# A change to a kernel

A Trainium2 kernel in raw Bass. Each change is traced through the code before it is run; then its result is given, and at the end why.

## The inputs

From the reference program:

~~~python
D_MODEL = 1024
BATCH = 1
SEQ = 1024
DEPTH = 1
CHUNK = 64
HEAD_DIM = 64
EPS = 1e-6
ROPE_THETA = 10000.0
A_HEADS = 4
A_LEFT_CHUNKS = 8
A_BAND = (A_LEFT_CHUNKS + 1) * CHUNK
REL_CLIP = 128
B_HEADS = 4
IDX_HEADS = 4
IDX_DIM = 64
TOPK_MAX = 256
Q_BLOCK = 128
C_WIDTH = 512
C_BLOCKS = 8
C_BLOCK_DIM = C_WIDTH // C_BLOCKS
C_CONV = 4
LRU_C = 8.0
N_BRANCH = 3
A_WIDTH = A_HEADS * HEAD_DIM
B_WIDTH = B_HEADS * HEAD_DIM
MIX_WIDTH = A_WIDTH + B_WIDTH + C_WIDTH
D_FF = -(-8 * D_MODEL // (3 * 256)) * 256
IN_SPLITS = (A_WIDTH, A_WIDTH, A_WIDTH,
             B_WIDTH, B_WIDTH, B_WIDTH,
             IDX_HEADS * IDX_DIM, IDX_DIM, IDX_HEADS,
             C_WIDTH, C_WIDTH,
             N_BRANCH * D_MODEL)
D_IN = sum(IN_SPLITS)
DEPTH_2 = 2
GRID_W = 64
CTX_LEN = 256
NEG = -1e30
ROPE_DIM = 64
A_HEADS_2 = 8
A_KV_HEADS = 2
A_HEAD_DIM = ROPE_DIM
A_WINDOW = 128
B_HEAD_DIM = ROPE_DIM
C_HEADS = 4
C_Q_RANK = 256
C_KV_RANK = 128
C_NOPE_DIM = 128
C_ROPE_DIM = ROPE_DIM
def setup_inputs(seed=0):
    out = dict(first_inputs(seed))
    for name, value in second_inputs(seed + 1).items():
        if name != "x":
            out[name + "_2"] = value
    return out
def setup_inputs(seed=0):
    import zlib
    import numpy as np
    out = dict(_drawn_inputs(seed))
    spreads = {}
    factors = {'g_mix': 4.74,
     'qk_gain_a': 8.0,
     'rel_bias': 8.0,
     'qk_gain_b': 8.0,
     'g_idx_k': 8.0,
     'conv_b': 2.806,
     'lru_ba': 8.0,
     'lru_bx': 8.0,
     'b_gate': 8.0,
     'g_ffn': 3.933,
     'ev_norm_g_2': 8.0,
     'ev_b_ada_2': 3.501,
     'ev_a_sink_2': 8.0,
     'ev_b_lambda_2': 8.0,
     'ev_b_subln_g_2': 8.0,
     'od_norm_g_2': 8.0,
     'od_b_ada_2': 5.267,
     'od_c_q_norm_g_2': 8.0,
     'od_c_kv_norm_g_2': 8.0,
     'od_d_rpb_2': 64.0,
     'final_norm_g_2': 9.018}
    for name, (base, spread) in spreads.items():
        noise = np.random.default_rng([zlib.crc32(name.encode()), seed]).standard_normal(out[name].shape)
        drawn = base * np.exp(spread * noise) if base else spread * noise
        out[name] = jnp.asarray(drawn.astype(out[name].dtype))
    for name, factor in factors.items():
        out[name] = (out[name] * factor).astype(out[name].dtype)
    return out
~~~

## The kernel

This version passes the check below. Parts that the changes do not touch are left out, as marked.

~~~python
import functools
import numpy as np
import concourse.bass as bass
from concourse import mybir
F = mybir.dt.float32
R = mybir.dt.float32r
ACT = mybir.ActivationFunctionType
ALU = mybir.AluOpType
AX = mybir.AxisListType
P = 128
T = 1024
TC = 1280
# ... lines 13 to 20 left out
def weight_tiles():
    tiles = [("ikw", 8, 68), ("iq0", 8, 128), ("iq1", 8, 128)]
# ... lines 23 to 29 stand in the diff
        tiles += [(f"{x[0]}v{x[1]}", 8, 128)]
        if n < 3:
# ... lines 32 to 66 left out
    at, out = 0, {}
# ... lines 68 to 71 left out
VECS = [("g_mix", 8), ("aq_g", 1), ("ak_g", 1), ("bq_g", 1), ("bk_g", 1), ("ik_g", 1), ("conv_w", 16),
        ("conv_b", 4), ("lru_ba", 4), ("lru_bx", 4), ("lam", 4), ("b_gate", 24), ("g_ffn", 8),
# ... lines 74 to 80 stand in the diff
        out[name] = (at, n)
        at += n
# ... lines 83 to 89 left out
class Lane:
# ... lines 91 to 93 left out
    def says(self, signal, key):
        signal.count += signal.by
        if signal.by == 1:
            self.n += 1
            who, n = self.name, self.n
            self.newest = (signal, key)
        else:
            who, n = signal, signal.count
        signal.table[key] = (signal.count, who, n, dict(self.seen))
        return signal.sem, signal.by
    def wait_ge(self, signal, key):
        if key not in signal.known:
            assert not self.e.real, key
            return
        count, who, n, past = signal.known[key]
        if self.seen.get(who, 0) >= n:
            return
        if self.e.real:
            self.e.engine.wait_ge(signal.sem, count)
        for x, m in past.items():
            if self.seen.get(x, 0) < m:
                self.seen[x] = m
        self.seen[who] = n
    def fence(self, at, wait=True):
# ... lines 118 to 122 left out
class Chip:
    def __init__(self, engine=None):
        self.engine, self.real = engine or self, engine is not None
    def count(self, *a, **k):
        return self
    then_inc = matmul = transpose = activation = copy = mul = dma_start = tensor_tensor = tensor_scalar = count
# ... lines 129 to 132 left out
        self.nc, self.at, self.n, self.marks = nc, (nc.sbuf_base + 63) // 64 * 64, 0, []
# ... lines 134 to 146 left out
        self.at = self.marks.pop()
    def over(self, at):
        self.marks.append(self.at)
        self.at = at
        return _Over(self)
class _Over:
    def __init__(self, mem):
        self.mem = mem
    def __enter__(self):
        return self.mem
    def __exit__(self, *a):
        self.mem.at = self.mem.marks.pop()
class Step:
    def __init__(self, kind, **what):
        self.kind = kind
        self.what = {name: list(x) if isinstance(x, list) else x for name, x in what.items()}
    def __getitem__(self, name):
        return self.what.get(name)
# ... lines 165 to 171 stand in the diff
        made = {name: Signal(nc, name) for name in SIGNALS}
        self.all = list(made.values())
        (self.eps, self.lin, self.mean, self.swap, self.tok, self.qk, self.turn, self.pv, self.idx, self.lrum, self.mod, self.peak, self.cross, self.side, self.rows,
# ... lines 175 to 181 stand in the diff
        self.ring = [Signal(nc, f"ring{n}", 16) for n in range(RING)]
        self.out = Signal(nc, "out", 16)
        self.all += self.move + self.gate_store + self.raw + self.ring + [self.out]
    def again(self):
        for s in self.all:
            s.again()
class Plan:
    def __init__(self, nc, S):
        self.nc, self.S, self.steps, self.n = nc, S, [], 0
        self.PS = nc.alloc_psum_tensor("PS", [P, 4096], F)
        self.bank_free = [[] for _ in range(8)]
# ... lines 193 to 199 left out
    def add(self, kind, **what):
        self.steps.append(Step(kind, **what))
    def bank(self, b):
        return self.PS[:, 512 * b:512 * b + 512]
# ... lines 204 to 211 left out
    def move(self, out, in_, after=(), on="pool"):
        n = self.id()
        if on == "act":
            slot = self.gate_stores % GATE_STORES
            self.gate_stores += 1
            signal, before = self.S.gate_store[slot], self.gates_moved[slot]
            self.gates_moved[slot] = (signal, n)
        else:
            slot = self.moves % MOVES
            self.moves += 1
            signal, before = self.S.move[slot], self.moved[slot]
# ... lines 223 to 231 left out
        self.jobs, self.left, self.done = jobs, steps, 0
    def pull(self, n):
        for _ in range(n):
# ... lines 235 to 239 left out
        for _ in self.jobs:
# ... lines 241 to 253 left out
class Attention:
    def __init__(self, p, mem, s_banks, pt_banks, o_banks, fill_banks, E, second=(), two=False, plain=False):
        self.p, self.S = p, p.S
# ... lines 257 to 268 left out
    def use(self, E, free=()):
# ... lines 270 to 331 left out
    def queue(self, u):
# ... lines 333 to 359 left out
        def multiply(g, r, there):
            last = g == len(groups) - 1
            h, l = ([None if x is None else x[:, 256 * i:256 * i + 256] for i in range(2)] for x in (self.pth[r], self.ptl[r]))
            if two:
                rows = [slice(64 * i, 64 * i + 64) for i in range(2)]
# ... lines 365 to 375 left out
            if last:
                out, rows, gate, free = u["evac"]
# ... lines 378 to 389 left out
    def both(self, fronts):
# ... lines 391 to 404 left out
        halves.sort(key=lambda x: (x["t"], x["h"]))
        passes = whole + halves
        first, last, written = {}, {}, {}
# ... lines 408 to 502 left out
class Crossed:
    def __init__(self, p, mem, ring, o_banks, fill_banks, np=4):
        self.p, self.S, self.PS = p, p.S, p.PS
        self.ring, self.o_banks, self.fill_banks = ring, o_banks, fill_banks
        self.P = [mem([P, 2, 512]) for _ in range(np)]
        self.acc = [mem([P, 2, 512]) for _ in range(2)]
        self.scratch = mem([P, 3, 512])
        self.U, self.L, self.G = (self.scratch[:, i, :] for i in range(3))
# ... lines 511 to 513 left out
        self.nr = self.nx = 0
# ... lines 515 to 527 left out
        r, at, free = self.next_ring()
        n = self.p.id()
        parts, ops = [], []
# ... lines 531 to 540 left out
    def tops(self, mm, m, after, m_free, mw=None, mc=None, sinks=(), sink=None, p_=None, ph=None, pl=None):
        r, at, free = self.next_ring()
        n = self.p.id()
        S = self.S
        rows = mm.shape[1]
# ... lines 546 to 553 left out
        r, at, free = self.next_ring()
# ... lines 555 to 565 left out
        for c, w, L, X in masks:
# ... lines 567 to 600 left out
        self.before = [(self.S.lo, ("x", x["n"]))]
    def gather(self, x, q0, qn, values, first, last, after, one=None, extra=None):
# ... lines 603 to 615 left out
        free = [t for b in self.o_banks for t in self.p.bank_free[b]] if first else []
        self.p.add("gather", x=x["n"], lead=lead, sums=sums, there=there, free=free, after=list(after))
        self.last_pv = (self.S.pv, ("x", x["n"]))
    def settle(self, w, gate=None, gate_there=(), y=None, y_free=(), then=None):
# ... lines 620 to 622 left out
        U, L, G = self.U[:, 0:w], self.L[:, 0:w], self.G[:, 0:w]
        parts = [(L, o[1]), (U, o[0])]
# ... lines 625 to 672 left out
def schedule(nc, S, w, vec_d, cst_d, tab_d, xT, ctxT, biasA, biasD, lruw, out):
    W_AT, _ = weight_offsets()
    V_AT, NVEC = offsets(VECS)
    C_AT, NCST = offsets(CONSTS)
    p = Plan(nc, S)
    mem = Memory(nc)
    PS, bank, bank_free, take, move = p.PS, p.bank, p.bank_free, p.take, p.move
# ... lines 680 to 696 left out
    rc, lam_t, nsink, epst = small[:, 0:32], small[:, 32:40], small[:, 40:48], small[:, 48:49]
    mods = {kind: (mem([P, 24, 2]), mem([P, 8, 2])) for kind in ("ev", "od")}
    csil = mem([P, 16])
    def vc(name, i=0, n=1):
        a = V_AT[name][0] + i
        return vec[:, a:a + n]
    def cc(name, r=P, n=None):
        a, m = C_AT[name]
        return cst[0:r, a:a + (n or m)]
    ident = cc("ident")
    p.ident, p.nsink, p.lam_t, p.vc = ident, nsink, lam_t, vc
    order = [x for x in weight_tiles() if x[0][:2] not in ("ea", "oa")]
# ... lines 709 to 711 left out
    parts = {}
    def w_load(upto):
        while st["load"] < min(upto, len(order)):
# ... lines 715 to 718 left out
            p.add("wload", i=i, out=raw[s][:, 0:kt * m], in_=w[at:at + P * kt * m].rearrange("(p c) -> p c", p=P),
                  signal=S.raw[s], free=raw_free[s])
# ... lines 721 to 738 left out
        _, kt, m = order[i]
# ... lines 740 to 750 left out
    def linear_steps(name, rhs, chunks, evac, rows=P, banks=None, ahead=2, ks=None):
# ... lines 752 to 766 left out
        for _ in linear_steps(*args, **kw):
            pass
    def two_sets(jobs, first, then, side, **kw):
        for name, rhs, evac in jobs:
# ... lines 771 to 773 left out
        for _ in steps:
# ... lines 775 to 783 left out
        done = 0
# ... lines 785 to 801 left out
    def split(hi, lo, src, after=()):
# ... lines 803 to 810 left out
        def add(self, c, x, tn, after=()):
            self.flush()
            r = self.rs[c][:, 0:tn]
            n = p.id()
            if c not in self.t:
                p.add("square", n=n, x=x, q=r, r=None, after=list(after))
                self.t[c] = [(S.square, n)]
                return
            i = self.n % len(self.sq)
            self.n += 1
            p.add("square", n=n, x=x, q=self.sq[i][:, 0:tn], r=None, after=list(after) + self.free[i])
            self.behind = n, c, i, r, self.sq[i][:, 0:tn]
# ... lines 823 to 828 left out
    def norm_bufs(ns, nr, nt, pieces=None):
# ... lines 830 to 832 left out
    def roots(b, tiles, after, width=1, eps=True, at_=None):
# ... lines 834 to 838 left out
        p.add("cols", n=n, parts=[(o[:, width * y:width * y + width], terms) for y, terms in enumerate(tiles)],
              after=list(after), free=bank_free[b])
        p.add("root", n=n, rs=d, ps=o, eps=epst[:, 0:1] if eps else None, free=rc_free[s] if at_ is None else [])
        bank_free[b] = [(S.root, n)]
        return n, d, s, width, at_ is None
    def spread(b, of, y0, tn, m=P):
        n, d, s, width, shared = of
        parts = []
# ... lines 847 to 860 left out
        for _ in norm_steps(out_events, *args, **kw):
            pass
        return out_events
    def norm_steps(out_events, src, kt, ones, chunks, g, shift, ready, hi, lo, bufs, sums=None, only=None, own=None):
# ... lines 865 to 877 left out
        def rest_of():
            m, key, how = low.pop(0)
# ... lines 880 to 907 left out
        evac.events = events
# ... lines 909 to 912 left out
    def post(items, bufs, between=None, after=()):
# ... lines 914 to 916 left out
        for w0 in range(0, len(work), deep):
# ... lines 918 to 923 left out
            normed = [c for c in batch if c["gain"] is not None]
# ... lines 925 to 927 left out
                c["of"] = roots(take(), by_tiles(c["x"], c["tn"], heads(c["rows"])), [(S.square, n)], c["rows"] // 64)
# ... lines 929 to 936 left out
            for c in batch:
                if c["swap"]:
                    b = take()
                    o = bank(b)[0:c["rows"], 0:c["tn"]]
                    cos, sin = (tabs[0:c["rows"], i, c["t0"]:c["t0"] + c["tn"]] for i in range(2))
# ... lines 942 to 948 left out
            last = []
# ... lines 950 to 960 left out
        for _ in token_major_steps(z, tiles, parts_, z_events, None, out_t):
# ... lines 962 to 975 left out
    def post_steps(items, bufs, banks, done):
        free = [[] for _ in bufs]
        work = [(it, t0, tn) for it in items for t0, tn in it[1]]
        for w0 in range(0, len(work), len(bufs)):
# ... lines 980 to 983 left out
            normed = [c for c in batch if c["gain"] is not None]
# ... lines 985 to 990 left out
                c["of"] = roots(take(banks), by_tiles(c["x"], c["tn"], heads(P)), [c["sq"]], 2)
# ... lines 992 to 1000 left out
            for c in batch:
                if c["swap"]:
                    b = take(banks)
                    o = bank(b)[:, 0:c["tn"]]
                    cos, sin = (tabs[:, a, c["t0"]:c["t0"] + c["tn"]] for a in range(2))
# ... lines 1006 to 1014 left out
        for n, _ in enumerate(main):
# ... lines 1016 to 1019 left out
    def y_store(j, yt, n, after=()):
        return move(y_d[j][:, 0:n], yt[:, 0:n], after)
    with mem:
        mem([P, 7872])
        low_end = mem.at
        X = mem([P, 8, T])
        bufs = [norm_bufs(2, 1, 3) for _ in CH1]
        ld, blam = mem([P, 64]), mem([P, 256])
    t_c = [move(vec[:, :], vec_d[:, 0:NVEC]), move(cst[:, :], cst_d)]
    t_x = {(k, t0): move(X[:, k, t0:t0 + tn], xT[k][:, t0:t0 + tn]) for t0, tn in CH1 for k in range(8)}
    t_blam = move(blam[:, :], vec_d[:, NVEC:NVEC + 256])
    t_tab = move(tabs[:, :, :], tab_d[0].rearrange("a p t -> p a t"))
    p.add("begin", eps=epst[:, :], after=t_c)
    w_load(NRAW)
    with mem:
# ... lines 1035 to 1060 stand in the diff
            lambda k: [t_x[k, CH1[c][0]]], lambda k, t0, tn: Hh[:, k, t0:t0 + tn], lambda k, t0, tn: Hl[:, k, t0:t0 + tn],
            (bufs[c][0], {c: bufs[c][1][0]}, bufs[c][2], bufs[c][3]), sums, [c], take)
# ... lines 1063 to 1070 left out
    p.add("cond", csil=csil[:, :], cond=vc("cond", 0, 16))
    first = first_norm(0, first_sums(0))
# ... lines 1073 to 1075 left out
    m_fetch(RING, [t_x[7, 0]])
    finish(first)
    with mem:
        score = [mem([P, 128 * (b + 1)]) for b in range(8)]
        with mem:
            z = [mem([P, T]) for _ in range(3)]
            assert mem.at <= low_end
            iqh, iql = [mem([P, T], R) for _ in range(2)], [mem([P, T], R) for _ in range(2)]
            ikh, ikl = mem([P, T], R), mem([P, T], R)
            tmp = [mem([P, 512]) for _ in range(8)]
# ... lines 1086 to 1092 stand in the diff
                gens.append(linear_steps(name, h_rhs, CH1, e_, rows=r, ahead=3 - j))
                ev.append(e_.events)
            ik, q0, q1 = gens
            def steps_of(g, n):
                for _ in range(n):
# ... lines 1098 to 1106 stand in the diff
            steps_of(q1, 4)
            finish(second)
            normed = [t for k in range(8) for t in h_ready[k, 512]]
            steps_of(q1, 4)
            p.add("ready", on="dve", after=[t_tab])
            p.add("ready", on="pool", after=[t_tab] + normed)
            p.add("ready", on="act", after=normed)
            items = {"k": (z[2], 64, vc("ik_g"), ikh, ikl, ev[0]), "q0": (z[0], P, None, iqh[0], iql[0], ev[1]),
# ... lines 1115 to 1135 left out
            def begin(name, c):
# ... lines 1137 to 1140 left out
                cos, sin = (tabs[0:rows_, a, t0:t0 + tn] for a in range(2))
                n = t_of["rot", name, c] = p.id()
                p.add("rotate", n=n, o=bank(b)[0:rows_, 0:tn], swap=cc("swap32", rows_, rows_), z=zz[0:rows_, t0:t0 + tn],
                      cos=cos, sin=sin, x=x, y=y, after=t_of.get((name, c), events[c:c + 1]), free=bank_free[b],
# ... lines 1145 to 1170 left out
            steps_of(q1, 4)
            begin("k", 0)
            begin("k", 1)
# ... lines 1174 to 1191 stand in the diff
                  ident=ident[64:68, 64:68], wi=wi[:, :, :], after=ev[0], free=bank_free[b])
            bank_free[b] = [(S.score, "wi")]
            p.add("ready", on="pe", after=qk_t + [d1, d2])
            r_free = [[], []]
            nr = 0
            for b in range(2, 8):
                n = 128 * (b + 1)
                sc = score[b]
                for h in range(4):
# ... lines 1201 to 1205 left out
                    p.add("index", n=m, parts=[(PS[:, 512 * s0 + c0:512 * s0 + c0 + min(512, n - c0)],
# ... lines 1207 to 1209 left out
                          ps=PS[:, 512 * s0:512 * s0 + n], relu=relu[nr % 2][:, 0:n], wi=wi[:, b, h:h + 1], sc=sc[:, :],
                          free=free, free_relu=r_free[nr % 2], h=h, b=b, edge=sc[0:64, n - 64:n])
                    for x_ in banks:
# ... lines 1213 to 1222 stand in the diff
            c8, nc8, sa, sb_, sc_, sd_ = (mem([P, 4]) for _ in range(6))
            p.add("decay", lam=vc("lam", 0, 4), c8=c8[:, :], nc8=nc8[:, :], sa=sa[:, :], sb=sb_[:, :], sc=sc_[:, :],
# ... lines 1225 to 1232 left out
            gl = [mem([P, T]) for _ in range(4)]
            gate = [mem([P, T]) for _ in range(2)]
# ... lines 1235 to 1247 stand in the diff
                modulate()
            def lru_conv(c):
                p.add("conv", c=c, gl=gl[c][:, :], gl_done=gl_t[c], u=u[:, :], x=[xc[c][:, j:j + T] for j in range(4)],
                      w=[vc("conv_w", 4 * j + c) for j in range(4)], b=vc("conv_b", c), x_done=xc_t[c])
# ... lines 1252 to 1267 left out
            for n_g in range(24):
                d, i, x = n_g // 3, n_g % 3, n_g % 2
                gd, gf, g_t = gate[x], g_free[x], []
                def ev_s(o, t0, tn, done):
                    n = p.id()
                    p.add("sigmoid", n=n, d=gd[:, t0:t0 + tn], o=o, bias=vc("b_gate", 8 * i + d),
                          after=[done] + gf)
                    g_t.append((S.evac, n))
                    return [(S.evac, n)]
# ... lines 1277 to 1295 stand in the diff
            yt = zv
            qh, ql, kh, kl = (mem([P, T], R) for _ in range(4))
# ... lines 1298 to 1392 left out
    with mem:
# ... lines 1394 to 1404 left out
        for d in range(8):
            get, kt, release, event = w_get(f"wb{d}")
            for c, (t0, tn) in enumerate(CH1):
                for place, (i, k0, k1) in enumerate(((2, 4, 8), (0, 0, 2), (1, 2, 4))):
                    b = take()
                    key = (f"wb{d}", c, i)
# ... lines 1411 to 1425 left out
    with mem:
        X = mem([P, 8, TC])
# ... lines 1428 to 1454 left out
        def modulated(kind, bufs, sums, only):
            m_, g_ = mods[kind]
# ... lines 1457 to 1515 left out
        mod, gs = mods["ev"]
# ... lines 1517 to 1521 left out
    with mem:
        at = Crossed(p, mem, [(0, 1), (2, 3)], (4, 5), [6, 7])
# ... lines 1524 to 1540 left out
        def turned(z, events):
# ... lines 1542 to 1544 left out
            for t0, tn in CH1:
                n = p.id()
                cos, sin = (tabs[:, a, t0:t0 + tn] for a in range(2))
# ... lines 1548 to 1558 left out
        for n, _ in enumerate(steps):
# ... lines 1560 to 1577 left out
        row_free, m_free = [], []
# ... lines 1579 to 1611 left out
        for j in range(4):
# ... lines 1613 to 1645 left out
            m_free = [stored]
# ... lines 1647 to 1678 left out
        ev = {}
# ... lines 1680 to 1720 left out
        done = []
        for _ in next_steps(CHE, {"k": "fk0"}, None):
            pass
        for _ in weave(next_steps(CHE, {"v": "fv0"}, None), rotate_steps("k", done), 2):
# ... lines 1725 to 1821 left out
    with mem:
        X = mem([P, 8, TC])
# ... lines 1824 to 1839 left out
        mod, gs = mods["od"]
# ... lines 1841 to 1845 left out
        at = Attention(p, mem, [[0, 1], [2, 3]], [4, 5], [6], [7], [mem([P, T]) for _ in range(6)], two=True)
# ... lines 1847 to 1917 left out
    with mem:
# ... lines 1919 to 1966 left out
        with mem.over(h_at):
# ... lines 1968 to 1993 left out
            def rotated_steps(i, banks, turned_t):
# ... lines 1995 to 1999 left out
                for t0, tn in CH1:
                    n = p.id()
                    cos, sin = (tabs[:, a, t0:t0 + tn] for a in range(2))
# ... lines 2003 to 2080 left out
    with mem.over(h_at):
        mem([P, TC])
        late = [(mem([P, T], R), mem([P, T], R)) for _ in range(4)]
        X = mem([P, 8, T])
# ... lines 2085 to 2095 left out
        def final_steps(c):
            t0, tn = CH1[c]
            sums.flush()
            of = roots(take(), by_tiles(rs[c], tn, cc("o1024")[:, 0:1]), sums.t[c])
# ... lines 2100 to 2111 left out
    pe.e.engine.matmul(o, L[0], X[0], start=start, stop=False)
    pe.e.engine.matmul(o, L[0], X[1], start=False, stop=False)
    return pe.e.engine.matmul(o, L[1], X[0], start=False, stop=stop)
def tensor_program(pe, p):
    S, e, PS, ident = p.S, pe.e.engine, p.PS, p.ident
    for s in p.steps:
# ... lines 2118 to 2128 left out
        elif s.kind == "lin":
# ... lines 2130 to 2136 left out
            if s["last"]:
                m.then_inc(*pe.says(S.lin, s["key"]))
# ... lines 2139 to 2147 left out
        elif s.kind == "rows":
# ... lines 2149 to 2153 left out
            m.then_inc(*pe.says(S.rows, s["n"]))
# ... lines 2155 to 2168 left out
        elif s.kind == "wi":
# ... lines 2170 to 2173 left out
            for i, z in enumerate(s["blocks"]):
                m = e.transpose(PS[:, s["out"] + 4 * i:s["out"] + 4 * i + 4], z, s["ident"])
            m.then_inc(*pe.says(S.idx, "wi"))
        elif s.kind == "index":
            for ev in s["free"]:
                pe.wait_ge(*ev)
            for o, q, k in s["parts"]:
                m = matmul3(pe, o, q, k, True, True)
# ... lines 2182 to 2191 stand in the diff
            for ev in s["free"]:
                pe.wait_ge(*ev)
# ... lines 2194 to 2232 left out
        elif s.kind == "peak":
# ... lines 2234 to 2237 left out
            last = len(s["parts"]) - 2
            for i, (o, q, k) in enumerate(s["parts"]):
                m = e.matmul(o, q, k, start=True, stop=True)
                if i >= last:
                    m.then_inc(*pe.says(S.peak, (s["n"], i - last)))
# ... lines 2243 to 2247 left out
        elif s.kind == "cross":
# ... lines 2249 to 2252 left out
            last = len(s["passes"]) - 2
            for i, (o, L, X, start, stop) in enumerate(s["passes"]):
                m = e.matmul(o, L, X, start=start, stop=stop)
                if i >= last:
                    m.then_inc(*pe.says(S.cross, (s["n"], i - last)))
# ... lines 2258 to 2270 left out
def scalar_program(act, p):
    S, e = p.S, act.e.engine
    for s in p.steps:
# ... lines 2274 to 2285 left out
        elif s.kind == "move" and s["on"] == "act":
# ... lines 2287 to 2290 left out
            e.dma_start(s["out"], s["in_"]).then_inc(*act.says(s["signal"], n))
        elif s.kind == "wprep":
# ... lines 2293 to 2295 left out
            e.copy(s["hi"], s["src"]).then_inc(*act.says(S.hi, ("w", s["i"])))
        elif s.kind == "split":
            for ev in s["after"]:
                act.wait_ge(*ev)
            e.copy(s["hi"], s["src"]).then_inc(*act.says(S.hi, n))
# ... lines 2301 to 2309 left out
        elif s.kind == "normed":
            act.wait_ge(S.scale, n)
            if s["sh"] is None:
                e.copy(s["hi"], s["q"]).then_inc(*act.says(S.hi, n))
            else:
                e.activation(s["hi"], s["q"], ACT.Identity, bias=s["sh"]).then_inc(*act.says(S.hi, n))
        elif s.kind == "copy":
            for ev in s["after"]:
                act.wait_ge(*ev)
            if s["scale"] == 1.0:
                e.copy(s["d"], s["o"]).then_inc(*act.says(S.evac, n))
# ... lines 2321 to 2330 left out
        elif s.kind == "ffnu":
# ... lines 2332 to 2334 left out
            e.copy(s["hi"], s["x"]).then_inc(*act.says(S.hi, n))
# ... lines 2336 to 2339 left out
        elif s.kind == "lambda":
            act.wait_ge(S.lru, ("lambda", 1))
            e.activation(s["lam"][:, 4:6], s["lam"][:, 2:4], ACT.Exp).then_inc(*act.says(S.lruact, "lambda"))
        elif s.kind == "index":
            act.wait_ge(S.idx, n)
# ... lines 2345 to 2350 stand in the diff
            act.wait_ge(S.lru, "abs")
            e.activation(s["sb"], s["sb"], ACT.Exp, scale=-1.0).then_inc(*act.says(S.lruact, "decay"))
# ... lines 2353 to 2383 left out
        elif s.kind == "turn" and s["on"] == "act":
# ... lines 2385 to 2387 left out
            e.copy(s["h"], s["src"]).then_inc(*act.says(S.hi, ("pt", s["u"], s["g"])))
# ... lines 2389 to 2401 left out
        elif s.kind == "tops":
# ... lines 2403 to 2406 left out
            if s["sink"] is not None:
                act.wait_ge(S.evac, (n, "m"))
                e.activation(s["p"], s["m"].bitcast(F), ACT.Exp, bias=s["sink"]).then_inc(*act.says(S.exp, (n, "sink")))
                act.wait_ge(S.exp, (n, "sink"))
                e.copy(s["ph"], s["p"]).then_inc(*act.says(S.hi, (n, "sink")))
# ... lines 2412 to 2417 left out
        elif s.kind == "settle":
# ... lines 2419 to 2421 left out
            for i, (d, o) in enumerate(s["parts"]):
                e.copy(d, o).then_inc(*act.says(S.evac, (n, i)))
# ... lines 2424 to 2433 left out
def vector_program(dve, p):
    S, e = p.S, dve.e.engine
    for s in p.steps:
# ... lines 2437 to 2445 left out
                dve.wait_ge(*ev)
# ... lines 2447 to 2452 stand in the diff
        elif s.kind == "split":
# ... lines 2454 to 2485 left out
        elif s.kind == "rotated":
            dve.wait_ge(S.cos, n)
# ... lines 2488 to 2494 left out
        elif s.kind == "lambda":
            lam, bl = s["lam"], s["blam"]
            dve.wait_ge(*s["after"])
            for i in range(2):
                if i:
                    dve.wait_ge(S.lru, ("lambda", 0))
                e.tensor_tensor_reduce(s["ld"], bl[2 * i], bl[2 * i + 1], 1.0, 0.0, ALU.mult, ALU.add,
                                       lam[:, 2 + i:3 + i]).then_inc(*dve.says(S.lru, ("lambda", i)))
            dve.wait_ge(S.lruact, "lambda")
            e.tensor_tensor(lam[:, 0:1], lam[:, 4:5], lam[:, 5:6], ALU.subtract).then_inc(*dve.says(S.lru, ("lambda", 2)))
            dve.wait_ge(S.lru, ("lambda", 2))
            e.tensor_scalar(lam[:, 1:2], lam[:, 0:1], 0.8 - 0.6, -1.0, ALU.add, ALU.mult)
            e.tensor_scalar(s["nsink"], s["sink"], -1.0, None, ALU.mult).then_inc(*dve.says(S.lru, "lambda"))
# ... lines 2508 to 2546 left out
        elif s.kind == "decay":
            lam, sa, sb, sc, sd = s["lam"], s["sa"], s["sb"], s["sc"], s["sd"]
            e.tensor_scalar(sa, lam, -1.0, None, ALU.mult).then_inc(*dve.says(S.lru, "minus"))
            dve.wait_ge(S.lru, "minus")
            e.tensor_tensor(sb, sa, lam, ALU.max).then_inc(*dve.says(S.lru, "abs"))
# ... lines 2552 to 2589 left out
        elif s.kind == "scan":
# ... lines 2591 to 2602 left out
            for ev in s["free"]:
                dve.wait_ge(*ev)
# ... lines 2605 to 2611 stand in the diff
                e.scalar_tensor_tensor(out=gs, in0=m, scalar=1.0, in1=s["g"], op0=ALU.add,
                                       op1=ALU.mult).then_inc(*dve.says(S.lru, ("gs", kind, x)))
        elif s.kind == "gain":
            e.tensor_scalar(s["out"], s["g"], 0.125, None, ALU.mult).then_inc(*dve.says(S.scale, ("gain", s["of"])))
        elif s.kind == "gain8":
            e.tensor_scalar(s["out"], s["g"], 1.0 - (0.8 - 0.6), None, ALU.mult).then_inc(*dve.says(S.scale, "gain8"))
        elif s.kind == "edges":
# ... lines 2619 to 2621 left out
            m.then_inc(*dve.says(S.bias, s["key"]))
            dve.wait_ge(S.bias, s["key"])
        elif s.kind == "inner":
            for ev in s["after"]:
                dve.wait_ge(*ev)
            e.tensor_copy(s["out"], s["b"]).then_inc(*dve.says(S.bias, (n, "copy")))
            dve.wait_ge(S.bias, (n, "copy"))
# ... lines 2629 to 2631 left out
        elif s.kind == "merge":
            key = s["key"]
            dve.wait_ge(S.lin, key)
            dve.wait_ge(*s["gate_there"])
            if s["place"] == 0:
                for ev in s["free"]:
                    dve.wait_ge(*ev)
                e.tensor_tensor(s["mg"], s["o"], s["gate"], ALU.mult).then_inc(*dve.says(S.merge, (key, "x")))
            else:
                if s["place"] == 2:
                    dve.wait_ge(S.merge, ((key[0], key[1], 0), "sum"))
                e.tensor_tensor(s["t"], s["o"], s["gate"], ALU.mult).then_inc(*dve.says(S.merge, (key, "x")))
                dve.wait_ge(S.merge, (key, "x"))
                e.tensor_tensor(s["mg"], s["mg"], s["t"], ALU.add).then_inc(*dve.says(S.merge, (key, "sum")))
# ... lines 2646 to 2695 left out
                e.tensor_scalar(bound, bound, p.nsink[:, f["sink"]:f["sink"] + 1], None,
                                ALU.min).then_inc(*dve.says(S.max, (n, "bound")))
# ... lines 2698 to 2724 left out
                e.tensor_scalar(rs, rs, total0, p.lam_t[:, 1:2], ALU.mult, ALU.mult).then_inc(*dve.says(S.norm, (n, "lam")))
# ... lines 2726 to 2786 left out
        elif s.kind == "added":
# ... lines 2788 to 2790 left out
            for i, (d, a, b) in enumerate(s["ops"]):
                last = i == len(s["ops"]) - 1
# ... lines 2793 to 2799 left out
                e.scalar_tensor_tensor(out=s["L"], in0=s["t"], scalar=1.0, in1=s["L"], op0=ALU.add,
                                       op1=ALU.mult).then_inc(*dve.says(S.norm, (n, "gate")))
# ... lines 2802 to 2805 left out
        elif s.kind == "times":
            U, L, of = s["U"], s["L"], s["of"]
# ... lines 2808 to 2831 left out
def gpsimd_program(pool, p):
    S, e = p.S, pool.e.engine
    for s in p.steps:
# ... lines 2835 to 2851 left out
        elif s.kind == "wprep" and s["on"] == "pool":
            pool.wait_ge(S.hi, ("w", s["i"]))
            e.tensor_tensor(s["lo"], s["src"], s["hi"].bitcast(F), ALU.subtract).then_inc(*pool.says(S.lo_g, ("w", s["i"])))
        elif s.kind == "rotate":
# ... lines 2856 to 2858 left out
            e.tensor_tensor(s["x"], s["z"], s["cos"], ALU.mult).then_inc(*pool.says(S.cos, n))
        elif s.kind == "xpad":
            for x in s["xc"]:
                m = e.memset(x, 0.0)
            m.then_inc(*pool.says(S.pad, "xc"))
        elif s.kind == "soft1":
            f = s["f"]
            if f["pad_at"]:
# ... lines 2867 to 2870 left out
                m.then_inc(*pool.says(S.pad, f["n"]))
        elif s.kind == "colmask":
            pool.wait_ge(*s["after"])
            e.tensor_tensor(s["b"], s["b"], s["m"], ALU.add).then_inc(*pool.says(S.colmask, n))
def sync_program(sp, p):
    S, e = p.S, sp.e.engine
    for s in p.steps:
        if s.kind == "wload":
            for ev in s["free"]:
                sp.wait_ge(*ev)
            e.dma_start(s["out"], s["in_"]).then_inc(*sp.says(s["signal"], ("w", s["i"])))
        elif s.kind == "eload":
            for ev in s["free"]:
                sp.wait_ge(*ev)
            e.dma_start(s["out"], s["in_"]).then_inc(*sp.says(s["signal"], ("ea", s["n"])))
# ... lines 2886 to 2891 left out
    S = Signals(nc)
    p = schedule(nc, S, *io)
    fences = {}
    for _ in range(4):
        S.again()
        tensor_program(Lane("PE", Chip(), fences), p)
# ... lines 2898 to 2905 left out
            tensor_program(Lane("PE", Chip(e), fences), p)
# ... lines 2907 to 2925 left out
def constants():
    p = np.arange(P)
# ... lines 2928 to 2932 left out
    j = np.arange(384)
    out["win"] = np.where(np.abs(p[:, None] - j[None, :] + 128) <= 128, 0.0, NEG)
# ... lines 2935 to 2940 stand in the diff
    inv = f(1) / (10000.0 ** e.astype(np.float64)).astype(f)
    t = np.arange(T)
    ang = (t.astype(f)[:, None] * inv[None, :]).astype(f)
    ang1 = np.concatenate([ang, ang], axis=1)
    inv2 = (10000.0 ** (-np.arange(16) / 16)).astype(f)
# ... lines 2946 to 2948 left out
    d = np.arange(64)
# ... lines 2950 to 2954 left out
def layout(inp):
# ... lines 2956 to 2958 left out
    aq, ak, av, bq, bk, bv, iq, ik, iw, cx, cy, gtw = np.split(wi, cuts, axis=1)
    ev = np.split(i["ev_w_in_2"][0], np.cumsum([512, 128, 128, 512, 512, 512]), axis=1)
    od = np.split(i["od_w_in_2"][0], np.cumsum([256, 128, 64, 512, 512, 512]), axis=1)
# ... lines 2962 to 2965 left out
    parts = {}
    def cols(a, j):
        return a[:, 128 * j:128 * j + 128]
# ... lines 2969 to 2989 left out
    for d in range(8):
        for n in range(3):
            parts[f"gt{n}_{d}"] = cols(gtw, 8 * n + d)
        for n, a in (("wb", i["w_branch"][0]), ("wo", i["w_out"][0]), ("eo", eo),
                     ("oo", i["od_w_out_2"][0]), ("eg", eg), ("og", od[6])):
            parts[f"{n}{d}"] = cols(a, d)
# ... lines 2996 to 2999 left out
    for f in range(DFF // 128):
# ... lines 3001 to 3008 stand in the diff
        w[a:a + P * kt * m] = parts[name].reshape(kt, P, m).transpose(1, 0, 2).reshape(-1)
    def two(v):
        return np.concatenate([v, v])[:, None]
    vecs = {
# ... lines 3013 to 3016 left out
        "lam": columns(i["lru_lambda"][0]), "b_gate": columns(i["b_gate"][0]), "g_ffn": columns(i["g_ffn"][0]),
# ... lines 3018 to 3036 left out
    lru = np.zeros((P, 4, 2, P), np.float32)
# ... lines 3038 to 3057 left out
~~~

## The check

Each version is built for the chip and then run in the instruction-level simulator with its race detector on. The run must end, and the outputs must be finite and agree with the reference within bounds. A version can fail by a data race, a semaphore race, a deadlock, NaN or inf, wrong values, a read of memory that it has not written, or a refusal by the build. The simulator fills memory that was never written with NaN and refuses most reads of bytes that still belong to an earlier tile.

## Change 1, to the kernel above

~~~diff
--- before.py
+++ after.py
@@ -23,7 +23,7 @@
     for j in range(4):
         tiles += [(f"cx{j}", 8, 128), (f"cy{j}", 8, 128)]
     tiles += [(f"gt{i}_{d}", 8, 128) for d in range(8) for i in range(3)]
-    tiles += [(f"{x}{m}", 8, 128) for x in ("ea", "oa") for m in range(24)]
+    tiles += [(f"{x}{m}", 2, 512) for x in ("ea", "oa") for m in range(24)]
     tiles += [("aq0", 8, 128), ("ak0", 8, 128)]
     pairs = ["a0", "a1", "b0", "b1"]
     for n, x in enumerate(pairs):
@@ -74,7 +74,7 @@
         ("ev_g", 8), ("ev_b", 24), ("sink", 8), ("sinkT", 4), ("subln", 1), ("od_g", 8), ("od_b", 24),
         ("qn_g", 2), ("kvn_g", 1), ("fin_g", 8), ("cond", 16), ("blam", 256)]
 CONSTS = [("ident", 128), ("o1024", 128), ("o64", 128), ("o256", 128), ("o128", 128), ("swap32", 128),
-          ("win", 384), ("col", 64)]
+          ("win", 384), ("col", 64), ("pick", 2)]
 def offsets(table):
     at, out = 0, {}
     for name, n in table:
@@ -165,7 +165,7 @@
 SIGNALS = ["eps", "lin", "mean", "swap", "tok", "qk", "turn", "pv", "idx", "lrum", "mod", "peak", "cross", "side", "rows",
            "evac", "hi", "square", "root", "shift", "exp", "gateact", "lruact",
            "lo", "sumsq", "recip", "scale", "rot", "addx", "merge", "max", "norm", "score", "topk", "lru", "bias", "outd",
-           "lo_g", "cos", "pad", "scaled", "colmask", "outg"]
+           "lo_g", "cos", "pad", "scaled", "colmask", "outg", "modt", "clear"]
 MOVES, GATE_STORES, RING = 12, 4, 2
 class Signals:
     def __init__(self, nc):
@@ -175,7 +175,7 @@
          self.evac, self.hi, self.square, self.root, self.shift, self.exp, self.gateact, self.lruact,
          self.lo, self.sumsq, self.recip, self.scale, self.rot, self.addx, self.merge, self.max, self.norm, self.score,
          self.topk, self.lru, self.bias, self.outd,
-         self.lo_g, self.cos, self.pad, self.scaled, self.colmask, self.outg) = self.all
+         self.lo_g, self.cos, self.pad, self.scaled, self.colmask, self.outg, self.modt, self.clear) = self.all
         self.move = [Signal(nc, f"move{n}", 16) for n in range(MOVES)]
         self.gate_store = [Signal(nc, f"gate_store{n}", 16) for n in range(GATE_STORES)]
         self.raw = [Signal(nc, f"raw{n}", 16) for n in range(2)]
@@ -1035,26 +1035,43 @@
         whi.append(mem([P, 1024], R))
         wlo.append(mem([P, 1024], R))
         ring = [mem([P, T]) for _ in range(RING)]
-    m_bank = {"ev": 6, "od": 7}
-    m_all = [(kind, m_) for kind in ("ev", "od") for m_ in range(24)]
-    m_next, m_fetched = [0], [0]
+        m_rows = mem([P, 512])
+        assert mem.at <= low_end - 3 * 4 * T
+    m_all = [(kind, c, r) for kind in ("ev", "od") for c in range(6) for r in range(2)]
+    m_next, m_fetched, m_held, m_free = [0], [0], [], []
+    p.add("modclear", d=bank(7))
     def m_fetch(upto, after=()):
         while m_fetched[0] < min(upto, 48):
             n = m_fetched[0]
-            kind, m_ = m_all[n]
-            at_ = W_AT[f"{kind[0]}a{m_}"][0]
+            kind, c, r = m_all[n // 2]
+            at_ = W_AT[f"{kind[0]}a{4 * c + 2 * r + n % 2}"][0]
             p.add("eload", n=n, out=ring[n % RING][:, :], in_=w[at_:at_ + P * 1024].rearrange("(p c) -> p c", p=P),
-                  signal=S.ring[n % RING], free=list(after) + [(S.mod, m_all[n - RING])] * (n >= RING))
+                  signal=S.ring[n % RING], free=list(after) + [(S.mod, m_all[(n - RING) // 2])] * (n >= RING))
             m_fetched[0] += 1
-    def modulate(last=False):
+    def m_turn():
+        while m_held:
+            key, rows = m_held.pop()
+            at_ = 3072 + (48 if key[0] == "od" else 0) + 8 * key[1]
+            p.add("modt", key=key, parts=[(PS[:, at_ + 2 * i:at_ + 2 * i + 2], rows[:, 128 * i:128 * i + 128]) for i in range(4)],
+                  pick=cc("pick"))
+            m_free[:] = [(S.modt, key)]
+    def modulate(last=False, rows_free=()):
         n = m_next[0]
         m_next[0] += 1
-        kind, m_ = m_all[n]
-        at_ = 512 * m_bank[kind] + 2 * m_
-        p.add("mod", of=kind, m=m_, L=[ring[n % RING][:, 128 * k:128 * k + 128] for k in range(8)],
-              o=PS[:, at_:at_ + 2], csil=csil, after=(S.ring[n % RING], ("ea", n)))
+        m_turn()
+        kind, c, r = m_all[n]
+        parts_ = []
+        for i in range(4):
+            k, x = 4 * r + i, (2 * n + i // 2) % RING
+            parts_.append((PS[32 * i:32 * i + 2, 3584:4096], csil[:, 2 * k:2 * k + 2], ring[x][:, 512 * (i % 2):512 * (i % 2) + 512]))
+        p.add("mod", key=m_all[n], parts=parts_, first=r == 0, free=bank_free[7] if r == 0 else [],
+              after=[(S.ring[(2 * n + i) % RING], ("ea", 2 * n + i)) for i in range(2)])
+        if r:
+            p.add("modrows", key=(kind, c), done=(S.mod, m_all[n]), d=m_rows[:, :], o=bank(7), free=list(m_free) + list(rows_free))
+            bank_free[7] = [(S.evac, ("mod", kind, c))]
+            m_held.append(((kind, c), m_rows))
         if not last:
-            m_fetch(n + 1 + RING)
+            m_fetch(2 * (n + 1) + RING)
     def first_norm(c, sums=None):
         return norm_steps(
             h_ready, lambda k, t0, tn: X[:, k, t0:t0 + tn], 8, cc("o1024"), CH1, lambda k, _: vc("g_mix", k), None,
@@ -1086,7 +1103,9 @@
             relu = [mem([P, T]) for _ in range(2)]
             wi = mem([P, 8, 4])
             late_ring = [mem([P, T]) for _ in range(RING)]
-            late_end = mem.at
+            mem([P, 160])
+            rows_at = mem.at
+            late_rows = mem([P, 512])
             gens, ev = [], []
             for j, (name, r) in enumerate((("ikw", 68), ("iq0", P), ("iq1", P))):
                 e_ = copy_to(lambda t0, tn, j=j, r=r: z[(2, 0, 1)[j]][0:r, t0:t0 + tn])
@@ -1098,9 +1117,8 @@
                     next(g)
             late_sums = first_sums(1)
             second = first_norm(1, late_sums)
-            for _ in range(3):
-                steps_of(ik, 2)
-                modulate()
+            steps_of(ik, 6)
+            modulate()
             steps_of(ik, 2)
             steps_of(q0, 8)
             next(second)
@@ -1174,18 +1192,17 @@
             begin("q0", 1)
             finish(q1)
             modulate()
+            p.add("lambda", blam=[blam[:, 64 * i:64 * i + 64] for i in range(4)], ld=ld[:, :], lam=lam_t, after=t_blam,
+                  sink=vc("sink", 0, 8), nsink=nsink[:, :])
             k_t = end("k", 0) + end("k", 1)
             d1 = move(ikh[64:128, :], ikh[0:64, :], k_t)
             d2 = move(ikl[64:128, :], ikl[0:64, :], k_t)
             begin("q1", 1)
-            modulate()
-            modulate()
             end("q0", 1)
             modulate(last=True)
             end("q1", 1)
-            modulate(last=True)
-            ring = late_ring
-            m_fetch(m_next[0] + RING, normed + [(S.mod, m_all[m_next[0] - 1])])
+            ring, m_rows = late_ring, late_rows
+            m_fetch(2 * m_next[0] + RING, normed + [(S.mod, m_all[m_next[0] - 1])])
             b = take()
             o = PS[:, 512 * b:512 * b + 32].rearrange("p (a c) -> p a c", c=4)
             p.add("wi", blocks=[z[2][64:68, 128 * i:128 * i + 128] for i in range(8)], out=512 * b, o=o,
@@ -1213,10 +1230,8 @@
                         bank_free[x_] = [(S.evac, m)]
                     r_free[nr % 2] = [(S.score, (b, h))]
                     nr += 1
-                    if nr % 3 == 0:
-                        modulate(nr > 18)
-            p.add("lambda", blam=[blam[:, 64 * i:64 * i + 64] for i in range(4)], ld=ld[:, :], lam=lam_t, after=t_blam,
-                  sink=vc("sink", 0, 8), nsink=nsink[:, :])
+                    if nr % 4 == 0:
+                        modulate(nr == 24, [(S.lru, "lambda")])
             p.fence(False)
         with mem:
             m8 = [mem([P, 8]) for _ in range(2)]
@@ -1235,13 +1250,14 @@
             p.add("xpad", xc=[xc[c][:, 0:3] for c in range(4)])
             u, i_, a_, th = (mem([P, T]) for _ in range(4))
             ring = [mem([P, T]) for _ in range(RING)]
-            m_fetch(m_next[0] + RING, [(S.mod, m_all[m_next[0] - 1])])
+            m_rows = mem([P, 512])
+            assert m_rows is not late_rows and mem.at == rows_at + 2048
+            m_fetch(2 * m_next[0] + RING, [(S.mod, m_all[m_next[0] - 1])])
             xc_t, gl_t = [], []
             for c in range(4):
                 e1 = copy_to(lambda t0, tn: xc[c][:, 3 + t0:3 + t0 + tn])
                 linear(f"cx{c}", h_rhs, CH1, e1)
                 xc_t.append(e1.events + [(S.pad, "xc")])
-                modulate()
                 e1 = copy_to(lambda t0, tn: gl[c][:, t0:t0 + tn])
                 linear(f"cy{c}", h_rhs, CH1, e1)
                 gl_t.append(e1.events)
@@ -1277,19 +1293,20 @@
                 if n_g == LRU_AT[0]:
                     lru_conv(0)
                 for n, _ in enumerate(linear_steps(f"gt{i}_{d}", h_rhs, CH1, ev_s)):
-                    if n == 7:
+                    if n == 7 and n_g % 2 == 0 and m_next[0] < len(m_all):
                         modulate()
                 g_free[x] = [move(g_d[8 * i + d], gd[:, :], g_t, on="act")]
                 if n_g in LRU_AT:
                     lru_scan(LRU_AT.index(n_g))
             st["lo"] = "dve"
-            for kind in ("ev", "od"):
-                b, (mod, gs) = m_bank[kind], mods[kind]
-                o = PS[:, 512 * b:512 * b + 48].rearrange("p (a c) -> p a c", c=2)
+            m_turn()
+            for n, kind in enumerate(("ev", "od")):
+                mod, gs = mods[kind]
+                o = PS[:, 3072 + 48 * n:3072 + 48 * n + 48].rearrange("p (a c) -> p a c", c=2)
                 bb = vc(f"{kind}_b", 0, 24).rearrange("p (a c) -> p a c", c=1).to_broadcast([P, 24, 2])
                 p.add("mods", of=kind, mod=mod[:, :, :], o=o, b=bb,
                       gs=[(gs[:, :, s], mod[:, 8:16, s]) for s in range(2)], g=vc(f"{kind}_g", 0, 8))
-                bank_free[b] = [(S.lru, ("mods", kind))]
+                bank_free[6] = [(S.lru, ("mods", kind))]
             p.fence(False)
         with mem:
             zq, zk, zv = (mem([P, T]) for _ in range(3))
@@ -2182,10 +2199,19 @@
             m.then_inc(*pe.says(S.idx, s["n"]))
         elif s.kind == "mod":
             pe.wait_ge(S.gateact, "cond")
-            pe.wait_ge(*s["after"])
-            for k in range(8):
-                m = e.matmul(s["o"], s["L"][k], s["csil"][:, 2 * k:2 * k + 2], start=k == 0, stop=k == 7)
-            m.then_inc(*pe.says(S.mod, (s["of"], s["m"])))
+            pe.wait_ge(S.clear, "mod")
+            for ev in s["after"]:
+                pe.wait_ge(*ev)
+            for ev in s["free"]:
+                pe.wait_ge(*ev)
+            for o, L, X in s["parts"]:
+                m = e.matmul(o, L, X, start=s["first"], stop=not s["first"])
+            m.then_inc(*pe.says(S.mod, s["key"]))
+        elif s.kind == "modt":
+            pe.wait_ge(S.evac, ("mod",) + s["key"])
+            for o, L in s["parts"]:
+                m = e.matmul(o, L, s["pick"], start=True, stop=True)
+            m.then_inc(*pe.says(S.modt, s["key"]))
         elif s.kind == "lrugate":
             pe.wait_ge(S.lru, ("u", s["c"], 3))
             pe.wait_ge(*s["after"])
@@ -2345,6 +2371,11 @@
             for ev in s["free_relu"]:
                 act.wait_ge(*ev)
             e.activation(s["relu"], s["ps"], ACT.Relu).then_inc(*act.says(S.evac, n))
+        elif s.kind == "modrows":
+            act.wait_ge(*s["done"])
+            for ev in s["free"]:
+                act.wait_ge(*ev)
+            e.copy(s["d"], s["o"]).then_inc(*act.says(S.evac, ("mod",) + s["key"]))
         elif s.kind == "cond":
             e.activation(s["csil"], s["cond"], ACT.Silu).then_inc(*act.says(S.gateact, "cond"))
         elif s.kind == "decay":
@@ -2447,6 +2478,8 @@
         elif s.kind == "ready" and s["on"] == "dve":
             for ev in s["after"]:
                 dve.wait_ge(*ev)
+        elif s.kind == "modclear":
+            e.memset(s["d"], 0.0).then_inc(*dve.says(S.clear, "mod"))
         elif s.kind == "wprep" and s["on"] == "dve":
             dve.wait_ge(S.hi, ("w", s["i"]))
             e.tensor_tensor(s["lo"], s["src"], s["hi"].bitcast(F), ALU.subtract).then_inc(*dve.says(S.lo, ("w", s["i"])))
@@ -2605,7 +2638,7 @@
             e.tensor_tensor(s["yc"], s["th"], s["gl"], ALU.mult).then_inc(*dve.says(S.lru, ("y", c)))
         elif s.kind == "mods":
             kind = s["of"]
-            dve.wait_ge(S.mod, (kind, 23))
+            dve.wait_ge(S.modt, ("od", 5))
             e.tensor_tensor(s["mod"], s["o"], s["b"], ALU.add).then_inc(*dve.says(S.lru, ("mods", kind)))
             dve.wait_ge(S.lru, ("mods", kind))
             for x, (gs, m) in enumerate(s["gs"]):
@@ -2935,6 +2968,7 @@
     c = np.arange(64)
     cs = np.clip(p % 64 - 8, 0, 48)[:, None]
     out["col"] = np.where((c[None, :] >= cs) & (c[None, :] < cs + 16), 0.0, NEG)
+    out["pick"] = (p[:, None] % 32 == np.arange(2)[None, :]) * 1.0
     cst = np.concatenate([out[n] for n, _ in CONSTS], axis=1).astype(np.float32)
     f = np.float32
     e = np.arange(0, 64, 2, dtype=f) / f(64)
@@ -3001,8 +3035,9 @@
         parts[f"fg{f}"] = cols(fi, f)
         parts[f"fu{f}"] = cols(fi[:, DFF:], f)
     for m in range(24):
-        parts[f"ea{m}"] = cols(i["ev_w_ada_2"][0], m)
-        parts[f"oa{m}"] = cols(i["od_w_ada_2"][0], m)
+        c, r = m // 4, m % 4
+        for n, a in (("ea", i["ev_w_ada_2"][0]), ("oa", i["od_w_ada_2"][0])):
+            parts[f"{n}{m}"] = a[256 * r:256 * r + 256, 512 * c:512 * c + 512]
     at, total = weight_offsets()
     w = np.empty(total, np.float32)
     for name, (a, kt, m) in at.items():
~~~

### Trace

1. The hunks, in order.
- `weight_tiles`: ea/oa tiles become (2, 512), still 1024 words a partition.
- `CONSTS`, `constants`: new `pick`, 2 columns, 1 where `p % 32` equals the column.
- Signals: `modt` (PE) and `clear` (DVE) are added.
- Modulation block: new `m_rows`, 24 keys `(kind, c, r)`, a `modclear` on bank 7, `m_turn` writing PS 3072.. (bank 6), new ring indices.
- `late_rows` at `rows_at` behind a 160-word pad; `late_end` is removed.
- Fewer `modulate` calls; `lambda` moves earlier; index loop calls at `nr % 4 == 0`.
- LRU phase: a third `m_rows` with an address assert; gate loop calls on even `n_g`.
- `mods` reads bank 6 for both kinds.
- Engine programs: new `mod`, `modt`, `modrows`, `modclear`; `mods` waits on `modt ("od", 5)`.
- `layout`: tile m is rows `256*(m%4)`, columns `512*(m//4)`.

2. Does the call count reach 24? The old total is 48. Shown old calls: 3 + 1 + 2 + 1 + 1 early, 8 in the index loop, 8 in the cx/cy loop, 24 in the gate loop, which is 48. So no call is hidden. New calls: 1 + 1 + 1 early (n = 0..2), 6 in the index loop (nr = 4..24, n = 3..8), 4 after `cy` (n = 9..12). The gate loop offers 12 even `n_g`; `m_next[0] < len(m_all)` stops it after 11 (n = 13..23). Total 24, and the closing `m_turn()` emits `("od", 5)`.

3. Do fetch and use agree? Fetch n has key `m_all[n // 2]` and tile `4c + 2r + n % 2`. `modulate(n)` waits on fetches 2n and 2n+1 and reads slot `i // 2`, columns `512*(i % 2)`. For i = 0..3 these are weight rows 512r + 128i, which is k = 4r + i, as used in `csil[:, 2k:2k+2]`. The layout `reshape(kt, P, m).transpose(1, 0, 2)` puts the second 128 rows at column 512. Indices match.

4. Ring reuse. Fetch n ≥ 2 waits on `(S.mod, m_all[(n-2)//2])`, the step that read that slot. Fetches 0,1 come at the start, 2,3 after n = 0, and 4,5 after n = 1. n = 2 is `last`, and fetches 6,7 go to `late_ring` after `normed` and `m_all[2]`. n = 8 is `last`, and `m_fetch(2*9 + 2)` brings 18,19 into the third ring after `p.fence(False)`. n = 23 is capped at 48. The increment sits on the fourth matmul; the Trainium skill, "TensorE: Matmul & The Clock Gate", states that matmuls end in program order, so it covers all four.

5. Are the `mod` matmuls legal and the sums right? Outputs are `PS[32i:32i+2, 3584:4096]`, 512 columns in bank 7, starting at partitions 0/32/64/96, with K = 128. These are column tiles of one row tile. With r = 0 each has `start=True` and clears only its own quadrant's bits, per the Trainium skill, "PSUM — Partial Sum Buffer". With r = 1 each accumulates in its quadrant. For n = 2,3 and n = 8,9 a group stays open across the index or LRU phases. That needs bank 7 untouched by `take` and by the index banks. Those lines are left out; the old code reserved banks 6 and 7 over the same span.

6. Is all of bank 7 written before `modrows` copies it? `e.copy(s["d"], s["o"])` reads 128 partitions, while matmuls write 8. `e.memset(s["d"], 0.0)` on DVE zeroes the bank, and every `mod` has `pe.wait_ge(S.clear, "mod")`. ACT waits on `S.mod`, so the memset precedes the copy. The start flag clears bits and leaves data, so the other 120 partitions stay 0. No NaN reaches `modt`.

7. Bank 7 conflicts. ACT reads after `(S.mod, (kind, c, 1))`. The next r = 0 step takes `free=bank_free[7]`, set to `(S.evac, ("mod", kind, c))`. The r = 1 step follows on PE with no reader between. The memset is the first access shown to the bank.

8. `modt` values. out[j, y] = sum over p of `rows[p, 128i + j] * pick[p, y]`, which adds the four quadrants' row y. Column is `3072 + 48*od + 8c + 2i`, so index m = 4c + i at 2m, as `mods` reads it. The end column, itself not written, is 3072 + 48 + 40 + 8 = 3168, inside bank 6. Each matmul is a closed group on its own columns, so later starts harm no data. `pick` lies in `cst`, loaded under `t_c`; PE's wait in `begin` is left out.

9. Bank 6 reads. Both `mods` steps wait on `(S.modt, ("od", 5))`, the last PE write there. `bank_free[6]` ends as the od read; the ev read precedes it, since od's add follows `dve.wait_ge(S.lru, ("mods", "ev"))`.

10. Reuse of the rows buffer. `modrows` waits on `m_free`, set by `m_turn` at the top of the following call. Key (ev,0): written at n = 1 into the early `m_rows`, read by `modt` at n = 2. (ev,1): written at n = 3 into `late_rows`. (ev,3): written at n = 7, read at n = 8, before the fence. So nothing is held across the fence. n = 9 writes the third `m_rows` and waits on `modt (ev,3)`, at the same address by the assert.

11. Does the early `m_rows` collide with `z` or `score`? `mem.at <= low_end - 3*4*T` leaves 12288 bytes, the size of three `z` tiles. `score` takes 128·36·4 = 18432 bytes, and with `z` 30720 of the 31488 below `low_end`. So the buffer lies below `z`, over `score`. Score writes follow index matmuls, which come after `modt (ev,0)` on PE and reach the writer through `S.idx`. The base of this block is left out, so the assert cannot be summed.

12. Does `late_rows` overlay live data? The index block sits over `X`, `bufs`, `ld` and `blam`. Its first write is at nr = 4 (n = 3), with `rows_free=[(S.lru, "lambda")]`, and ACT waited on `normed` in `ready`. The `"lambda"` increment follows the waits on `("lambda", 1)` through ACT and on `("lambda", 2)`, so both `blam` reads and `ld` writes are complete. The moved step now precedes nr = 4 in every program, so no cycle arises: DVE's reduce, ACT's Exp, DVE's subtract keep one order. `late_ring` DMAs carry no such wait; their offsets are unchanged except for the shift that the 2 words added to `cst` cause for all tiles behind it, and under the old order `lambda` read `blam` after them with right results, which places `blam` outside the ring.

13. The address assert `mem.at == rows_at + 2048` depends on allocations left out. `late_end` is removed, and no printed line still uses it. `cond` is added before the first `modulate`, so `csil` is written and awaited through `S.gateact`.

14. Weighing. No printed line shows a fault: counts, indices, zero fill and waits close. The riskiest new access is the ACT write of `late_rows` over `ld` and `blam`, closed by `modulate(nr == 24, [(S.lru, "lambda")])`. The remaining risk lies in the two asserts and in the builder's acceptance of the narrow column-tile outputs, which would be a refusal. The forecast is a pass.

Verdict before the run: it passes the check (chance of passing: 77 in 100).

### Result

The version passed the check.

## Why change 1 passed

A near version failed with a data race:

~~~text
PsumBankConflict: PSUM bank conflict (core 0): PE WRITE(PS) and the earlier DVE READ(PS) both use PSUM bank 6, partitions 0-31, and nothing orders them: the earlier instruction is DVE instruction #569 and engine PE is only synchronized with DVE instructions through #568.
Prior Instruction I-23525 : DVE TensorTensor out=[dt.float32@m12_61_set:[[48, 128], [1, 48]]] in=[dt.float32@PS_set+3072:[[4096, 128], [1, 48]], dt.float32@m8_57_set+85:[[181, 128], [1, 24], [0, 2]]] op=AluOpType.add  update:S[lru]++1
[cut]
~~~

From that version to this one:

~~~diff
--- before.py
+++ after.py
@@ -2639,5 +2639,5 @@
         elif s.kind == "mods":
             kind = s["of"]
-            dve.wait_ge(S.modt, (kind, 5))
+            dve.wait_ge(S.modt, ("od", 5))
             e.tensor_tensor(s["mod"], s["o"], s["b"], ALU.add).then_inc(*dve.says(S.lru, ("mods", kind)))
             dve.wait_ge(S.lru, ("mods", kind))
~~~

The tightest place is bank 6. The change puts both results there: "ev" in columns 3072 to 3119 and "od" in 3120 to 3167, all written by `modt` on PE. The `mods` step for "ev" reads its 48 columns on DVE. Different columns do not make that safe. The Trainium skill, "PSUM — Partial Sum Buffer", states that two engines on one bank and quadrant collide even at different addresses, so the guard goes by bank.

The line that holds it is `dve.wait_ge(S.modt, ("od", 5))`. It makes both reads wait for the last `modt` of all.

The near version had `dve.wait_ge(S.modt, (kind, 5))`. There the "ev" read waited only for ("ev", 5), while the six "od" `modt` steps wait only on `S.evac`, and no printed line orders the last of them against that read. The message shows this read: `PS_set+3072`, 48 columns, an add, against a PE write of bank 6 with nothing between them. It is cut before the PE instruction, which is likely the ("od", 5) `modt` from the closing `m_turn()`.

Before the change the wait by kind, `(kind, 23)`, was safe because `m_bank = {"ev": 6, "od": 7}` gave each kind its own bank. The passing run is a simulator run; a chip run is not run.

The trace in hindsight. Step 11 errs in two places, though its conclusion stands. The assert can be summed: its block follows the `low_end` block with no allocation printed between, and `whi`, `wlo`, `ring` and `m_rows` take 4096 + 4096 + 8192 + 2048 = 18432 bytes against a bound of 31488 − 12288 = 19200. The assert alone also does not put the buffer below `z`: from the same base `z` starts at 18432, 768 bytes under the bound, so it is the sum that keeps them apart. Step 9 decided it: both `mods` reads wait on `(S.modt, ("od", 5))`, the last `modt` write to bank 6. The counts recount: 3+1+2+1+1+8+8+24 = 48 old calls, 3+6+4+11 = 24 new, end column 3168, 18432 + 12288 = 30720 of 31488 bytes.

Steps 5, 8, 11 and 13 rested on left-out lines. Step 12 inferred from the old order that `blam` lies outside `late_ring`; no printed line shows it. The result settles, for the build and the simulator, both asserts, the two-partition matmul outputs, and that `take` does not disturb banks 6 and 7 while these steps use them.

To carry over. When a change packs two results that had a PSUM bank each into one bank, on the same quadrants, check that every reader of either result waits for the last matmul that writes the bank, not only for the last write of its own columns, or that the later matmuls wait for that reader.
